# A change to a kernel

A Trainium2 kernel in raw Bass. Each change is traced through the code before it is run; then its result is given, and at the end why.

## The inputs

From the reference program:

~~~python
D_MODEL = 1024
BATCH = 1
SEQ = 256
DEPTH = 2
N_META = 16
DN_HEADS = 4
DN_DK = 128
DN_DV = 128
DN_KEY = DN_HEADS * DN_DK
DN_VAL = DN_HEADS * DN_DV
CONV_W = 4
CHUNK = 64
SA_HEADS = 8
SA_DH = 64
SA_W = SA_HEADS * SA_DH
IDX_HEADS = 8
IDX_DH = 64
K_MAX = 256
Q_BLOCK = 128
ROPE_THETA = 10000.0
MIX_W = DN_VAL + SA_W
N_GROUPS = 4
EXP_PER_GROUP = 8
N_EXPERTS = N_GROUPS * EXP_PER_GROUP
TOP_K_IN_GROUP = 2
D_EXPERT = 256
DEEPNORM_ALPHA = (2.0 * DEPTH) ** 0.25
DEEPNORM_BETA = (8.0 * DEPTH) ** -0.25
SPLIT_SIZES = (DN_KEY, DN_KEY, DN_VAL, DN_VAL, DN_HEADS, DN_HEADS,
               SA_W, SA_W, SA_W, IDX_HEADS * IDX_DH, IDX_DH, IDX_HEADS)
SPLIT_POINTS = tuple(int(s) for s in np.cumsum(SPLIT_SIZES)[:-1])
D_IN_PROJ = int(sum(SPLIT_SIZES))
VALUE_COLS = (2, 8)
F32 = jnp.float32
MEM_LEN = 256
NSA_HEADS = 8
NSA_GROUPS = 2
NSA_HEAD_DIM = 64
CMP_BLOCK = 32
CMP_STRIDE = 16
CMP_HIDDEN = 4 * NSA_HEAD_DIM
SEL_BLOCK = 64
N_SEL = 16
WINDOW = 512
GLA_HEADS = 4
def setup_inputs(seed=0):
    out = dict(first_inputs(seed))
    for name, value in second_inputs(seed + 1).items():
        if name != "x":
            out[name + "_2"] = value
    return out
def setup_inputs(seed=0):
    import zlib
    import numpy as np
    out = dict(_drawn_inputs(seed))
    spreads = {}
    factors = {'dn_norm_g': 5.228,
     'b_grp': 5.007,
     'b_rtr': 4.242,
     'ln_mix_2': 5.64,
     'b_merge_2': 8.0,
     'nsa_q_norm_2': 8.0,
     'nsa_k_norm_2': 8.0,
     'cmp_pe_2': 29.596,
     'gla_b_gate_2': 8.0,
     'gla_norm_2': 8.0,
     'mem_norm_2': 8.0,
     'mem_q_norm_2': 8.0,
     'mem_k_norm_2': 8.0,
     'ln_mlp_2': 3.414}
    for name, (base, spread) in spreads.items():
        noise = np.random.default_rng([zlib.crc32(name.encode()), seed]).standard_normal(out[name].shape)
        drawn = base * np.exp(spread * noise) if base else spread * noise
        out[name] = jnp.asarray(drawn.astype(out[name].dtype))
    for name, factor in factors.items():
        out[name] = (out[name] * factor).astype(out[name].dtype)
    return out
~~~

## The kernel

This version passes the check below. Parts that the changes do not touch are left out, as marked.

~~~python
from contextlib import ExitStack
import numpy as np
import concourse.bass as bass
from concourse import mybir
F32 = mybir.dt.float32
I32 = mybir.dt.int32
ALU = mybir.AluOpType
ACT = mybir.ActivationFunctionType
AX = mybir.AxisListType
P = 128
D = 1024
KT = D // P
# ... lines 13 to 15 left out
T = SEQ + N_META
TILES = [(0, 16), (16, 128), (144, 128)]
# ... lines 18 to 37 left out
        before = self.last_in_slot[slot]
# ... lines 39 to 46 left out
        before = self.chunks[name][2]
        return None if before is None else (self.used, before)
def constants():
    i = np.arange(P)
    c = {}
    c["ident"] = np.eye(P)
# ... lines 53 to 60 left out
    c["causal"] = np.stack([(t[None, :] <= (t0 + i)[:, None]) for t0, _ in TILES], 1)
# ... lines 62 to 83 left out
    def others(self, names):
        return [name for name in self.arrays if name not in names]
AHEAD = 3
def load_ahead(nc, m, A, l, chunks=range(AHEAD)):
    w_in = A["w_in"].rearrange("l (k p) n -> l p k n", p=P)
    for c in chunks:
        w = m.W[:, c, :].rearrange("p (k n) -> p k n", k=KT)
        nc.sync.dma_start(w, w_in[l, :, :, 512 * c:512 * c + 512]).then_inc(m.ahead[c], 16)
def projection_time(n):
    if n < 12:
        return 4.0 * n
    if n < 15:
        return 48.0 + 2.0 * (n - 12)
    if n < 28:
# ... lines 98 to 104 stand in the diff
    W, ring, ps = m.W, m.ring, m.ps
    plan = [("conv", f"in{c}", 128 * j, 4 * c + j) for c in range(3) for j in range(4)]
    plan += [("bai", "in8", 0, j) for j in range(3)]
    plan += [("rope", "in8", 16, 0)]
    plan += [("rope", "in7", 128 * j, 1 + j) for j in range(4)]
    plan += [("rope", "in4", 128 * j, 5 + j) for j in range(4)]
    plan += [("rope", "in5", 128 * j, 9 + j) for j in range(4)]
    plan += [("sv", "in6", 0, j) for j in range(3)]
    plan += [("z", "in3", 128 * j, j) for j in range(4)]
    taker = {"conv": "act", "z": "act", "rope": "act", "sv": "act", "bai": "dve"}
    rope_dst = [m.ikT[:, :]] + [x[:, j, :] for x in (m.iqT, m.sqT, m.skT) for j in range(4)]
    turned = [(m.ikT[:, :].unsqueeze(1), 1), (m.iqT[:, :, :], 5), (m.sqT[:, :, :], 9), (m.skT[:, :, :], 13)]
    def taken(n):
        who = taker[plan[n][0]]
        return (S["proj_by_act"] if who == "act" else S["proj_by_dve"]), sum(taker[p[0]] == who for p in plan[:n + 1])
    def on_sync(sp):
# ... lines 121 to 137 left out
        def load(name):
# ... lines 139 to 147 left out
            elif name == "in8":
# ... lines 149 to 156 left out
        def swap(r):
            x, landed = turned[r]
# ... lines 159 to 177 left out
    def on_tensor(pe):
        last_chunk = None
        for n, (kind, chunk, c0, idx) in enumerate(plan):
            if n == 2:
                pe.wait_ge(S["params_loaded"], 16 * 6)
                nc.tensor.transpose(ps[7][:, 0:81], m.prm[0:81, :], m.ident[0:81, 0:81]).then_inc(S["params_turned"], 1)
# ... lines 184 to 195 left out
            for k in range(KT):
                st = dict(start=(k == 0), stop=(k == KT - 1))
                if kind == "sv":
                    t0, nt = TILES[idx]
                    mm = nc.tensor.matmul(bank[0:nt, 0:512], m.hT[:, k, t0:t0 + nt], w[:, k, :], **st)
                elif kind == "bai":
                    t0, nt = TILES[idx]
# ... lines 203 to 208 left out
    def on_scalar(act):
# ... lines 210 to 213 left out
        for n, (kind, chunk, c0, idx) in enumerate(plan):
            if kind != "bai":
# ... lines 216 to 218 left out
                if kind == "conv":
                    if idx >= 3:
                        act.wait_ge(S["conv"], idx - 2)
                    nc.scalar.activation(m.xpad[:, idx % 3, 3:3 + T], src[:, 0:T], ACT.Copy).then_inc(S["proj_by_act"], 1)
                    convs.append(idx)
                elif kind == "z":
                    nc.scalar.activation(m.zT[:, idx, :], src[:, 0:T], ACT.Copy).then_inc(S["proj_by_act"], 1)
                elif kind == "rope":
                    nc.scalar.activation(rope_dst[idx], src[:, 0:T], ACT.Copy).then_inc(S["proj_by_act"], 1)
                    act.drain().then_inc(S["rope_in"], 1)
                else:
                    nt = TILES[idx][1]
                    nc.scalar.activation(m.sv[0:nt, idx, :], src[0:nt, 0:512], ACT.Copy).then_inc(S["proj_by_act"], 1)
# ... lines 232 to 235 left out
    def on_vector(dve):
# ... lines 237 to 240 left out
        for n, (kind, chunk, c0, idx) in enumerate(plan):
            if kind == "conv":
                yield projection_time(n) + 4.2
                dve.wait_ge(S["proj_by_act"], idx + 1)
# ... lines 245 to 257 left out
            elif kind == "rope" and idx in (0, 4, 8, 12):
                yield projection_time(n) + 7.0
                r = idx // 4
                x, landed = turned[r]
# ... lines 262 to 271 left out
            elif kind == "bai":
                yield projection_time(n) + 2.0
                dve.wait_ge(S["proj"], n + 1)
                nt = TILES[idx][1]
# ... lines 276 to 280 left out
def delta_rule(nc, m, S, ctx):
    ps = m.ps
# ... lines 283 to 316 left out
    def end_time(c, k):
        return level_time(c, steps(TILES[c][1]) + 1) + k
    def earlier(c, extra):
        return sum(steps(TILES[b][1]) + extra for b in range(c % 2, c, 2))
# ... lines 321 to 325 left out
    def on_tensor(pe):
# ... lines 327 to 334 left out
        streams = [chunk_on_tensor(pe, c, t0, n) for c, (t0, n) in enumerate(TILES)]
# ... lines 336 to 341 left out
    def chunk_on_tensor(pe, c, t0, n):
# ... lines 343 to 357 left out
        for h in range(H):
            nc.tensor.transpose(lo[0:n, h * P:(h + 1) * P], k4[:, h, t0:t0 + n], m.ident[:, :])
        for h in range(H):
            mm = nc.tensor.transpose(hi[0:n, h * P:(h + 1) * P], v4[:, h, t0:t0 + n], m.ident[:, :])
# ... lines 362 to 371 left out
        for h in range(H):
            nc.tensor.transpose(lo[0:n, h * P:h * P + n], b.L[0:n, h, 0:n], m.ident[0:n, 0:n])
        for h in range(H):
            mm = nc.tensor.transpose(hi[0:n, h * P:h * P + n], b.A[0:n, h, 0:n], m.ident[0:n, 0:n])
# ... lines 376 to 415 left out
    def on_scalar(act):
# ... lines 417 to 434 left out
        yield from together([chunk_on_scalar(act, c, t0, n) for c, (t0, n) in enumerate(TILES)])
# ... lines 436 to 443 left out
    def chunk_on_scalar(act, c, t0, n):
# ... lines 445 to 455 left out
        nc.scalar.activation(b.AT[0:n, :, 0:n], b4(b.hi, n, n), ACT.Copy)
        q = earlier(c, 0)
        for v in range(1, steps(n) + 1):
            yield level_time(c, v + 0.25)
            act.wait_ge(S[f"d_LX{s}"], q + v)
            nc.scalar.activation(b.Pm[0:n, :, 0:n], b4(b.lo, n, n), ACT.Copy)
# ... lines 462 to 464 left out
        nc.scalar.activation(b.wT[:, :, 0:n], b4(b.lo, P, n), ACT.Copy)
        nc.scalar.activation(b.u[0:n, :, :], b4(b.hi, n), ACT.Copy)
# ... lines 467 to 474 left out
        nc.scalar.activation(oT[:, :, t0:t0 + n], b4(b.lo, P, n), ACT.Copy)
        act.drain().then_inc(S["d_oT"], 1)
    def on_vector(dve):
# ... lines 478 to 502 left out
        yield from together([chunk_on_vector(dve, c, t0, n) for c, (t0, n) in enumerate(TILES)])
# ... lines 504 to 512 left out
    def chunk_on_vector(dve, c, t0, n):
# ... lines 514 to 547 left out
        idn = over_heads(m.ident[0:n, 0:n], n, n)
# ... lines 549 to 585 left out
RANK_START = {1: 80.0, 2: 97.3}
ATTEND_START = {1: 115.0, 2: 155.0}
def sparse_attention(nc, m, S, ctx):
    ps = m.ps
    NH = 8
    def sb(name, shape):
        return ctx.enter_context(nc.sbuf_tensor(name, shape, F32))
    score = sb("s_score", [P, T])
    work = sb("s_work", [P, T])
    top = sb("s_top", [P, 8])
    keep = sb("s_keep", [P, T])
    bias = sb("s_bias", [P, 2, T])
    mx = sb("s_mx", [P, NH])
    den = sb("s_den", [P, NH])
    M = N_META
    short = sb("s_short", [M, 2, NH, M])
    short_bias = sb("s_short_bias", [M, M])
    short_mx = sb("s_short_mx", [M, 2, NH])
# ... lines 604 to 647 stand in the diff
                for h in range(NH):
                    mm = nc.tensor.matmul(ps[6 + h % 2][0:M, h // 2 * M:h // 2 * M + M], m.sqT[half(h), h // 2, 0:M], m.skT[half(h), h // 2, 0:M], start=True, stop=True)
                mm.then_inc(S["s_short_logit"], 1)
                yield at + 17
                pe.wait_ge(S["s_short_prob"], 1)
                for h in range(NH):
                    mm = nc.tensor.transpose(ps[6][0:M, M * h:M * h + M], short[:, 0, h, :], m.ident[0:M, 0:M])
                mm.then_inc(S["s_short_pT"], 1)
                yield at + 19
                pe.wait_ge(S["proj_by_act"], 12 + 13 + 1)
                pe.wait_ge(S["s_short_pT_sb"], 1)
# ... lines 659 to 689 stand in the diff
            ns = t0 + n
            for h in range(NH):
                q = (c - 1) * NH + h
                yield RANK_START[c] + 1.2 * h + 0.6
                act.wait_ge(S["s_idx"], q + 1)
                if q >= 2:
                    act.wait_ge(S["s_acc"], q - 1)
                nc.scalar.activation(rel[0:n, h % 2, 0:ns], ps[6 + h % 2][0:n, 0:ns], ACT.Relu, scale=0.125).then_inc(S["s_rel"], 1)
        for c in (1, 2):
            t0, n = TILES[c]
            ns = t0 + n
            at = ATTEND_START[c]
            a = c - 1
            yield at + 11
            act.wait_ge(S["s_max"], a + 1)
            for h in range(NH):
                yield at + 11 + 0.75 * h
                nc.scalar.activation(lg[0:n, h, 0:ns], lg[0:n, h, 0:ns], ACT.Exp, bias=mx[0:n, h:h + 1],
                                     accum_out=den[0:n, h:h + 1])
                if a == 0 and h == 4:
                    act.wait_ge(S["s_short_in"], 1)
                    nc.scalar.activation(short[:, 0, :, :], short[:, 0, :, :], ACT.Exp).then_inc(S["s_short_exp"], 1)
            act.drain().then_inc(S["s_exp"], 1)
            yield at + 18
            act.wait_ge(S["s_den"], a + 1)
            for h in range(NH):
                yield at + 18 + 0.5 * h
                nc.scalar.activation(lg[0:n, h, 0:ns], lg[0:n, h, 0:ns], ACT.Copy, scale=den[0:n, h:h + 1])
                if a == 0 and h == 1:
                    act.wait_ge(S["s_short_pT"], 1)
                    nc.scalar.activation(short[:, 1, :, :], ps[6][0:M, 0:NH * M].rearrange("s (h t) -> s h t", h=NH), ACT.Copy).then_inc(S["s_short_pT_sb"], 1)
                if a == 0 and h == 6:
# ... lines 722 to 737 stand in the diff
            t0, n = TILES[c]
            ns = t0 + n
            at = RANK_START[c]
            caus = m.causal[0:n, c, 0:ns]
            mask = bias[0:n, c - 1, 0:ns]
            for h in range(NH):
                q = (c - 1) * NH + h
                yield at + 1.2 * h + 1.0
                dve.wait_ge(S["s_rel"], q + 1)
                wi = m.bai[0:n, c, 8 + h:9 + h]
                if h == 0:
                    nc.vector.tensor_scalar(score[0:n, 0:ns], rel[0:n, 0, 0:ns], wi, None, ALU.mult)
                else:
                    nc.vector.scalar_tensor_tensor(score[0:n, 0:ns], rel[0:n, h % 2, 0:ns], wi, score[0:n, 0:ns], ALU.mult, ALU.add)
                dve.drain().then_inc(S["s_acc"], 1)
            yield at + 10.5
            nc.vector.tensor_scalar(mask, caus, -1.0, BIG, ALU.add, ALU.mult)
            nc.vector.tensor_tensor(score[0:n, 0:ns], score[0:n, 0:ns], caus, ALU.mult)
            dve.drain()
            nc.vector.tensor_tensor(work[0:n, 0:ns], score[0:n, 0:ns], mask, ALU.add)
            dve.drain()
            for r in range(TOP_K // 8):
                yield at + 10.6 + 0.8 * r
                nc.vector.max(top[0:n, :], work[0:n, 0:ns])
                dve.drain()
                nc.vector.match_replace(work[0:n, 0:ns], top[0:n, :], work[0:n, 0:ns], -3 * BIG)
                dve.drain()
            yield at + 17.1
            nc.vector.scalar_tensor_tensor(keep[0:n, 0:ns], work[0:n, 0:ns], -2 * BIG, caus, ALU.is_lt, ALU.mult)
            dve.drain()
            nc.vector.tensor_scalar(mask, keep[0:n, 0:ns], -1.0, BIG, ALU.add, ALU.mult)
            dve.drain()
        yield ATTEND_START[1] - 1
        nc.vector.tensor_scalar(short_bias[:, :], m.causal[0:M, 0, 0:M], -1.0, BIG, ALU.add, ALU.mult)
        dve.drain()
        for c in (1, 2):
            t0, n = TILES[c]
            ns = t0 + n
            at = ATTEND_START[c]
            a = c - 1
            mask = bias[0:n, a, 0:ns]
            for h in range(NH):
# ... lines 780 to 786 stand in the diff
            dve.drain()
            nc.vector.tensor_reduce(mx[0:n, :], lg[0:n, :, 0:ns], AX.X, ALU.max)
            dve.drain()
            nc.vector.tensor_scalar(mx[0:n, :], mx[0:n, :], -1.0, None, ALU.mult)
            dve.drain().then_inc(S["s_max"], 1)
            if a == 0:
                yield at + 12
                dve.wait_ge(S["s_short_logit"], 1)
                w = short[:, 0, :, :]
                for y in range(2):
                    nc.vector.scalar_tensor_tensor(w[:, y:NH:2, :], ps[6 + y][0:M, 0:NH // 2 * M].rearrange("s (h t) -> s h t", h=NH // 2), 0.125,
                                                   short_bias[:, :].unsqueeze(1).to_broadcast([M, NH // 2, M]), ALU.mult, ALU.add)
                dve.drain()
                nc.vector.tensor_reduce(short_mx[:, 0, :], w, AX.X, ALU.max)
                dve.drain()
                nc.vector.tensor_tensor(w, w, short_mx[:, 0, :].unsqueeze(2).to_broadcast([M, NH, M]), ALU.subtract)
                dve.drain().then_inc(S["s_short_in"], 1)
                yield at + 15.5
# ... lines 805 to 809 left out
                nc.vector.tensor_tensor(w, w, short_mx[:, 1, :].unsqueeze(2).to_broadcast([M, NH, M]), ALU.mult)
                dve.drain().then_inc(S["s_short_prob"], 1)
            yield at + 17
# ... lines 813 to 819 left out
def together(streams):
    order = [next(s, None) for s in streams]
    while any(o is not None for o in order):
        at, i = min((o, i) for i, o in enumerate(order) if o is not None)
        yield at
# ... lines 825 to 849 left out
        mm = nc.tensor.matmul(mean_bank[:, 0:T], m.mean_w[:, :], m.hT[:, k, :], start=(k == 0), stop=(k == KT - 1))
# ... lines 851 to 881 left out
def mix_and_route(nc, m, l, A, S):
    W, ring, ps = m.W, m.ring, m.ps
    with ExitStack() as ctx:
# ... lines 885 to 890 left out
        lg = sb("r_logits", [P, 3, 36])
# ... lines 892 to 894 left out
        col = sb("r_col", [P, 3, 6])
# ... lines 896 to 904 left out
        with nc.Block() as block:
# ... lines 906 to 923 left out
            def _(pe):
# ... lines 925 to 940 left out
                for k in range(KT):
                    pe.wait_ge(S["n1_done"], k + 1)
                    for c, (t0, n) in enumerate(TILES):
                        mm = nc.tensor.matmul(ps[2 + c][:, 0:36], m.hT[:, k, t0:t0 + P], m.w_route[:, k, :], start=(k == 0), stop=(k == KT - 1))
                mm.then_inc(S["r_logit"], 1)
                for c, (t0, n) in enumerate(TILES):
                    for y in range(2):
# ... lines 948 to 950 left out
                        for k in range(4):
                            mm = nc.tensor.transpose(ps[q % 2][0:n, k * P:(k + 1) * P], m.hT[:, 4 * y + k, t0:t0 + n], m.ident[:, :])
                        mm.then_inc(S["r_rows"], 1)
                pe.wait_ge(S["r_masks"], 1)
                for c, (t0, n) in enumerate(TILES):
# ... lines 956 to 963 left out
                for c, (t0, n) in enumerate(TILES):
                    for b in range(c + 1):
                        rows = TILES[b][1]
# ... lines 967 to 974 left out
            def _(act):
                on_act(act)
                def copy_rows(q):
                    nt = TILES[q // 2][1]
                    act.wait_ge(S["r_rows"], q + 1)
                    rows = m.rowsH[0:nt, q // 2, :].rearrange("t (k p) -> t p k", k=KT)[:, 64 * (q % 2):64 * (q % 2) + 64, :]
                    nc.scalar.activation(rows, ps[q % 2][0:nt, :].rearrange("t (p k) -> t p k", k=KT), ACT.Copy).then_inc(S["r_rows_sb"], 1)
# ... lines 982 to 989 left out
            def _(dve):
# ... lines 991 to 995 left out
                for c in range(3):
                    nc.vector.tensor_tensor(lg[:, c, :], ps[2 + c][:, 0:36], m.rows[:, 8:44], ALU.add)
                dve.drain()
                nc.vector.tensor_reduce(col[:, :, 0:1], lg[:, :, 0:4], AX.X, ALU.max)
# ... lines 1000 to 1004 left out
                nc.vector.tensor_tensor(r[:, :, 0:4], lg[:, :, 0:4], over(col[:, :, 0:1], 4), ALU.is_equal)
                nc.vector.tensor_tensor(ex[:, :, 0:4], lg[:, :, 0:4], over(col[:, :, 0:1], 4), ALU.subtract)
# ... lines 1007 to 1009 left out
                nc.vector.tensor_reduce(col[:, :, 1:2], r[:, :, 0:4], AX.X, ALU.max)
                dve.drain()
                nc.vector.tensor_tensor(r[:, :, 4:8], r[:, :, 0:4], over(col[:, :, 1:2], 4), ALU.is_equal)
# ... lines 1013 to 1016 left out
                nc.vector.tensor_tensor(experts_of(el[:, :, :]), experts_of(lg[:, :, 4:36]), g48, ALU.mult)
# ... lines 1018 to 1020 left out
                for s in range(2):
                    x = x8[:, :, 8 * s:8 * s + 8]
                    best, first, top = x8[:, :, 16:24], x8[:, :, 24 + 8 * s:32 + 8 * s], col[:, :, 2 + s:3 + s]
# ... lines 1024 to 1029 left out
                    nc.vector.tensor_reduce(col[:, :, 4:5], best, AX.X, ALU.max)
                    dve.drain()
                    nc.vector.tensor_tensor(first, best, over(col[:, :, 4:5], 8), ALU.is_equal)
# ... lines 1033 to 1036 left out
                nc.vector.tensor_tensor(ex[:, :, 4:5], col[:, :, 3:4], col[:, :, 2:3], ALU.subtract)
# ... lines 1038 to 1044 left out
                nc.vector.tensor_reduce(col[:, :, 5:6], ex[:, :, 0:4], AX.X, ALU.add)
                dve.drain()
                nc.vector.scalar_tensor_tensor(col[:, :, 5:6], ex[:, :, 4:5], 1.0, col[:, :, 5:6], ALU.add, ALU.mult)
                dve.drain()
                nc.vector.reciprocal(val[:, :, 2:3], col[:, :, 5:6])
# ... lines 1050 to 1087 left out
def experts(nc, m, l, A, S):
    ring, ps = m.ring, m.ps
    NB_ROW = MAX_GROUPS * BLOCKS_GROUP
    G = BLOCKS_GROUP
    with ExitStack() as ctx:
# ... lines 1093 to 1114 left out
        with nc.Block() as block:
# ... lines 1116 to 1133 left out
            def _(pe):
                n = later(pe)
                def gather(count):
                    pe.wait_ge(S["e_sel"], count)
                    for d in range(KT):
                        o = ps[d // 4][:, (d % 4) * P:(d % 4 + 1) * P]
                        for c, (t0, nt) in enumerate(TILES):
# ... lines 1141 to 1161 left out
                def turn(g):
                    pe.wait_ge(S["e_hid"], g + 1)
                    for f in range(2):
                        mm = nc.tensor.transpose(ps[3][:, f * P:(f + 1) * P], hid[:, f * P:(f + 1) * P], m.ident[:, :])
                    mm.then_inc(S["e_turn"], 1)
# ... lines 1167 to 1180 left out
                for v in range(4):
                    for c, (t0, nt) in enumerate(TILES):
                        mm = nc.tensor.matmul(ps[4 + v][:, t0:t0 + nt], spread[0:nt, c, v, :], m.ident[0:nt, 0:nt], start=True, stop=True)
                mm.then_inc(S["r_token_row"], 1)
                with pe.Fori(0, n) as g:
                    gather(g + 2)
                    turn(g)
# ... lines 1188 to 1190 left out
                turn(n)
# ... lines 1192 to 1204 left out
            def _(act):
                n = later(act)
                def copy_tokens(g):
                    act.wait_ge(S["e_gather0"], g + 1)
                    nc.scalar.activation(hs[:, 0:4, :], ps[0][:, :].rearrange("p (k s) -> p k s", k=4), ACT.Copy)
# ... lines 1210 to 1214 left out
                def results(g):
                    act.wait_ge(S["e_down"], g + 1)
                    act.wait_ge(S["e_part"], g * KT + KT)
                    for h in range(2):
                        nc.scalar.activation(y[:, 512 * h:512 * h + 512], ps[4 + h][:, :], ACT.Copy)
# ... lines 1220 to 1230 left out
            def _(dve):
# ... lines 1232 to 1260 left out
                def turned(g):
                    dve.wait_ge(S["e_turn"], g + 1)
                    nc.vector.tensor_copy(hidT[:, :, :], ps[3][:, 0:2 * P].rearrange("p (f s) -> p f s", f=2))
                    dve.drain().then_inc(S["e_hidT"], 1)
# ... lines 1265 to 1278 left out
                for c, (t0, nt) in enumerate(TILES):
# ... lines 1280 to 1295 left out
                with dve.Fori(0, n) as g:
                    copy_tokens(g + 1)
                    turned(g)
# ... lines 1299 to 1303 left out
                turned(n)
# ... lines 1305 to 1312 left out
SEMS1 = """params_loaded params_turned params_copied rows_loaded proj proj_by_act proj_by_dve rope_in rope_swapped rope_out conv conv_silu
# ... lines 1314 to 1317 left out
s_idx s_rel s_acc s_logit s_logit_sb s_max s_exp s_den s_prob s_pT s_pT_sb s_pv s_out
# ... lines 1319 to 1329 left out
def first_block(nc, ps, xT, A, x, meta):
    with ExitStack() as ctx:
# ... lines 1332 to 1338 left out
        m.ps, m.xT = ps, xT
        constant = Constants(nc, ctx, C)
        K = constant.buffers
        m.ident, m.ones, m.mean_w, m.cum = K["ident"], K["ones"], K["mean_w"], K["cum"]
        m.incl, m.level0, m.levelsT = K["incl"], K["level0"], K["levelsT"]
        m.causal, m.cos, m.sin = K["causal"], K["cos"], K["sin"]
        m.rank4, m.rank8, m.before, m.count, m.slot_id = K["rank4"], K["rank8"], K["before"], K["count"], K["slot_id"]
# ... lines 1346 to 1356 left out
        turned, copied, constants_in = sem("turned"), sem("copied"), sem("constants_in")
        with nc.sbuf_tensor("x_tok", [P, 3, D], F32) as xt, nc.Block() as block:
            @block.sync
            def _(sp):
# ... lines 1361 to 1363 left out
                constant.load(["ident"], start)
                load_ahead(nc, m, A, 0, (0,))
                constant.load(constant.others(["ident"]), constants_in)
# ... lines 1367 to 1369 left out
            def _(pe):
                pe.wait_ge(start, 64)
                for k in range(KT):
                    if k >= 4:
                        pe.wait_ge(copied, k - 3)
                    for c, (t0, n) in enumerate(TILES):
                        mm = nc.tensor.transpose(m.ps[k % 4][:, t0:t0 + n], xt[0:n, c, k * P:(k + 1) * P], m.ident[0:n, 0:n])
                    mm.then_inc(turned, 1)
            @block.vector
            def _(dve):
                nc.vector.memset(m.eps5[:, :], 1e-5)
                nc.vector.memset(m.eps6[:, :], 1e-6)
                for k in range(KT):
                    dve.wait_ge(turned, k + 1)
# ... lines 1384 to 1388 left out
        S = signals
        with nc.Fori(0, DEPTH) as l:
            with nc.sbuf_tensor("mixT", [P, 8, T], F32) as m.mixT:
                with ExitStack() as lay:
# ... lines 1393 to 1397 left out
                    m.sqT = lsb("sqT", [P, 4, T])
                    m.skT = lsb("skT", [P, 4, T])
                    m.iqT = lsb("iqT", [P, 4, T])
                    m.ikT = lsb("ikT", [P, T])
                    m.sv = lsb("sv", [P, 3, 512])
                    room = m.xT[:, :, :].rearrange("p k t -> p (k t)")
                    m.rope_tmp = room[:, 0:4 * T].rearrange("p (j t) -> p j t", j=4)
                    m.xpad = room[:, 4 * T:4 * T + 3 * (3 + T)].rearrange("p (j t) -> p j t", j=3)
# ... lines 1406 to 1435 left out
def constants2():
    i = np.arange(P)
    c = {"ident": np.eye(P), "mean_w": np.full((P, P), 1.0 / D), "mean128": np.full((P, P), 1.0 / P)}
# ... lines 1439 to 1468 left out
class Loads:
    def __init__(self, ring, items):
        self.ring, self.items, self.at = ring, items, 0
    def upto(self, sp, name):
        while True:
            n, dmas = self.items[self.at]
# ... lines 1475 to 1480 left out
            self.at += 1
# ... lines 1482 to 1485 left out
def weights2(nc, m, l, A, ring):
# ... lines 1487 to 1498 left out
    for at, name in enumerate(CHUNKS2):
        s = at if at < 12 else at + 2
# ... lines 1501 to 1505 left out
        elif name == "nkw":
            dmas = [(view(KT)[:, :, 0:280], w_in[l, :, :, 1024:1304]), (view(KT)[:, :, 280:296], w_in[l, :, :, IN2["glow"]:IN2["glow"] + 16])]
        elif name in columns:
            dmas = [(view(KT), w_in[l, :, :, columns[name]:columns[name] + 512])]
        elif name == "br0":
            w = view(4)
            dmas = [(w[0:64, :, :], br0[l, 0, 0, :, :, :]), (w[64:128, :, :], br0[l, 0, 1, :, :, :])]
        else:
# ... lines 1514 to 1516 left out
            elif kind == "cmp":
                dmas = [(view(16), cmp1[l, x, :, :, :])]
            elif kind == "br":
                dmas = [(view(4), br[l, x, :, :, :])]
            elif kind == "wo":
                dmas = [(view(KT), w_out[l, :, :, 512 * x:512 * x + 512])]
            elif kind == "mu":
# ... lines 1524 to 1608 left out
def products(nc, m, l, A, S, loads):
    ring, ps, W, F = m.ring, m.ps, m.W, m.products
# ... lines 1611 to 1632 left out
    def on_tensor(pe):
# ... lines 1634 to 1641 left out
        nc.tensor.transpose(ps[7][:, 0:87], m.prm[0:87, :], m.ident[0:87, 0:87]).then_inc(S["params_turned"], 1)
# ... lines 1643 to 1753 left out
    def on_scalar(act):
# ... lines 1755 to 1762 left out
        def copy(key, dst, rows=P, cols=S2):
            act.wait_ge(S["f_mm"], done(key))
            nc.scalar.activation(dst, bank(key)[0:rows, 0:cols], ACT.Copy).then_inc(S["f_act"], 1)
# ... lines 1766 to 1799 left out
        def gate(b, n, dst):
            act.wait_ge(S["f_mm"], done(("gate", b, n)))
            nc.scalar.activation(dst, bank(("gate", b, n))[:, 0:S2], ACT.Tanh, bias=m.half[:, KT * b + n:KT * b + n + 1], scale=0.5).then_inc(S["f_act"], 1)
# ... lines 1803 to 1814 left out
    def on_vector(dve):
# ... lines 1816 to 1819 left out
        nc.vector.tensor_scalar(m.half[:, :], m.prmT[:, 8:32], 0.5, None, ALU.mult)
# ... lines 1821 to 1891 left out
def heads2(nc, m, S, room):
    ps, F = m.ps, m.products
    take = Room(room)
# ... lines 1895 to 1905 left out
    def on_tensor(pe):
# ... lines 1907 to 1919 left out
        for x in range(2):
            for e in range(2):
                mm = nc.tensor.transpose(B[0][:, (2 * x + e) * 32:(2 * x + e) * 32 + NC2], gl[:, x, e * P:(e + 1) * P], m.ident[0:NC2, 0:NC2])
# ... lines 1923 to 1941 left out
    def on_scalar(act):
# ... lines 1943 to 1961 left out
        nc.scalar.activation(hidT, B[0][:, 0:128].rearrange("p (x e n) -> p x e n", x=2, e=2)[:, :, :, 0:NC2], ACT.Copy, scale=0.5)
# ... lines 1963 to 1965 left out
        nc.scalar.activation(kq[:, 0, :], B[1][:, 0:N_CMP], ACT.Copy)
# ... lines 1967 to 2028 left out
def native_sparse(nc, m, S, ctx, room):
    ps, F = m.ps, m.products
    def sb(name, shape):
        return ctx.enter_context(nc.sbuf_tensor(name, shape, F32))
    take = Room(room)
    p, pT, pcT = take(4, 2, S2), take(2, 4, P), take(4, P)
# ... lines 2035 to 2044 left out
    def on_tensor(pe):
        for u, (c, g) in enumerate(GROUP):
            hs = slice(64 * g, 64 * g + 64)
            ns = P * (c + 1)
# ... lines 2049 to 2058 left out
            for r in range(4):
# ... lines 2060 to 2062 left out
                elif u and r == 0:
                    pe.wait_ge(S["n_pT_sb"], 4 * u)
                qh = qk[hs, r, c * P:(c + 1) * P]
                nc.tensor.matmul(B[r % 2][:, 0:ns], qh, qk[hs, 4, 0:ns], start=True, stop=True)
                nc.tensor.matmul(B[r % 2][:, S2:S2 + ns], qh, qk[hs, 5, 0:ns], start=True, stop=True).then_inc(S["n_logit"], 1)
            yield order(u, 9)
            pe.wait_ge(S["n_prob"], u + 1)
            for r in range(4):
                mm = nc.tensor.transpose(cmp_bank[0:N_CMP, r * P:(r + 1) * P], pc[:, r, :], m.ident[:, :])
            mm.then_inc(S["n_pcT"], 1)
            for r in range(4):
# ... lines 2074 to 2077 left out
                for y in range(2):
                    for j in range(c + 1):
                        mm = nc.tensor.transpose(B[r % 2][:, (2 * y + j) * P:(2 * y + j + 1) * P], p[:, r, y, j * P:(j + 1) * P], m.ident[:, :])
# ... lines 2081 to 2086 left out
                for y, v in ((0, m.vs), (1, m.vwg)):
                    for j in range(c + 1):
                        nc.tensor.matmul(o, v[:, j, hs], pT[:, r % 2, 2 * y + j, :], start=(y == 0 and j == 0), stop=False)
                nc.tensor.matmul(o, m.vcmp[:, hs], pcT[0:N_CMP, r, :], start=False, stop=True).then_inc(S["n_pv"], 1)
    def on_scalar(act):
# ... lines 2092 to 2095 left out
        for u, (c, g) in enumerate(GROUP):
            ns = P * (c + 1)
            for r in range(4):
                yield order(u, 5.6 + 0.5 * r)
                act.wait_ge(S["n_max"], u + 1)
                for y in range(2):
                    nc.scalar.activation(p[:, r, y, 0:ns], p[:, r, y, 0:ns], ACT.Exp, bias=mx[:, r, y:y + 1], scale=0.125,
# ... lines 2103 to 2105 left out
            for r in range(4):
# ... lines 2107 to 2111 left out
                if c:
                    i = nc.scalar.activation(pT[:, r % 2, :, :], B[r % 2][:, :].rearrange("p (j q) -> p j q", q=P), ACT.Copy)
                else:
                    i = nc.scalar.activation(pT[:, r % 2, 0:4:2, :], B[r % 2][:, :].rearrange("p (j q) -> p j q", q=P)[:, 0:4:2, :], ACT.Copy)
# ... lines 2116 to 2119 left out
            nc.scalar.activation(m.o_nsa[hs, :, c * P:(c + 1) * P], out_bank[hs, :].rearrange("p (r q) -> p r q", r=4), ACT.Copy).then_inc(S["n_out"], 1)
    def on_vector(dve):
# ... lines 2122 to 2125 left out
        for u, (c, g) in enumerate(GROUP):
            ns = P * (c + 1)
            for r in range(4):
                yield order(u, r + 0.3)
                dve.wait_ge(S["n_logit"], 4 * u + r + 1)
                nc.vector.tensor_tensor(p[:, r, :, 0:ns], B[r % 2][:, :].rearrange("p (y s) -> p y s", y=2)[:, :, 0:ns],
                                        m.causal_bias[:, c, 0:ns].unsqueeze(1).to_broadcast([P, 2, ns]), ALU.add).then_inc(S["n_bias"], 1)
# ... lines 2133 to 2138 left out
            for r in range(0, 4, 2):
                yield order(u, 4.3 + 0.2 * r)
                nc.vector.tensor_reduce(mx[:, r:r + 2, 0:2], p[:, r:r + 2, :, 0:ns], AX.X, ALU.max)
# ... lines 2142 to 2161 left out
            for r in range(4):
                yield order(u, 8.3 + 0.15 * r)
                nc.vector.tensor_tensor(p[:, r, :, 0:ns], p[:, r, :, 0:ns], den[:, r, 0:2].unsqueeze(2).to_broadcast([P, 2, ns]), ALU.mult)
# ... lines 2165 to 2170 left out
def memory2(nc, m, S, ctx, room):
    ps, F = m.ps, m.products
# ... lines 2173 to 2177 left out
    take = Room(room)
    pT, p = take(2, 2, P), take(4, S2)
# ... lines 2180 to 2185 left out
    def turn_bank(h):
        return B[2] if h % 2 == 0 else B[1]
    def on_tensor(pe):
# ... lines 2189 to 2200 left out
        for c in range(2):
# ... lines 2202 to 2211 left out
            for h in range(4):
# ... lines 2213 to 2217 left out
                for j in range(2):
                    mm = nc.tensor.transpose(turn_bank(h)[:, j * P:(j + 1) * P], p[:, h, j * P:(j + 1) * P], m.ident[:, :])
# ... lines 2220 to 2222 left out
                for j in range(2):
                    mm = nc.tensor.matmul(B[0][:, h * P:(h + 1) * P], v[:, j, h * P:(h + 1) * P], pT[:, h % 2, j, :], start=(j == 0), stop=(j == 1))
                mm.then_inc(S["m_pv"], 1)
    def on_scalar(act):
# ... lines 2227 to 2249 left out
        for c in range(2):
# ... lines 2251 to 2259 left out
            nc.scalar.activation(m.o_mem[:, :, c * P:(c + 1) * P], B[0][:, :].rearrange("p (h q) -> p h q", h=4), ACT.Copy).then_inc(S["m_out"], 1)
    def on_vector(dve):
# ... lines 2262 to 2269 left out
        for c in range(2):
# ... lines 2271 to 2283 left out
            for h in range(4):
# ... lines 2285 to 2289 left out
                nc.vector.tensor_copy(pT[:, h % 2, :, :], turn_bank(h)[:, 0:256].rearrange("p (j q) -> p j q", j=2)).then_inc(S["m_pT_sb"], 1)
    return on_tensor, on_scalar, on_vector
def gated_linear(nc, m, S, room):
    ps, F = m.ps, m.products
    take = Room(room)
# ... lines 2295 to 2365 left out
    def on_scalar(act):
# ... lines 2367 to 2372 left out
        for u, (f, t) in enumerate(UNITS):
# ... lines 2374 to 2380 left out
            if t == 1:
                for a in range(2):
                    yield order(u, 5.3 + 0.1 * a)
                    act.wait_ge(S["g_far"], 2 * f + a + 1)
                    nc.scalar.activation(att[:, 2 * f + a, 2, :], B[a][:, 0:P], ACT.Copy, scale=0.125)
                act.drain().then_inc(S["g_far_sb"], 1)
        for h in range(4):
            yield END + 2 + 2 * h
            act.wait_ge(S["g_o"], h + 1)
            nc.scalar.activation(oT[:, h, :], B[h % 2][:, 0:S2], ACT.Copy).then_inc(S["g_o_sb"], 1)
# ... lines 2391 to 2457 left out
class Room:
    def __init__(self, room):
        self.room, self.at = room, 0
    def __call__(self, *shape):
        n = int(np.prod(shape))
        flat = self.room[:, self.at:self.at + n]
        self.at += n
# ... lines 2465 to 2467 left out
def mixers2(nc, m, l, A, S, loads):
    with ExitStack() as ctx:
# ... lines 2470 to 2491 left out
        m.half = sb("b_half", [P, 24])
# ... lines 2493 to 2498 left out
        memory = memory2(nc, m, S, ctx, room_g)
# ... lines 2500 to 2514 left out
    ring, ps, W = m.ring, m.ps, m.W
# ... lines 2516 to 2639 left out
def second_block(nc, ps, xT, A, out):
    with ExitStack() as ctx:
# ... lines 2642 to 2647 left out
        m.ps, m.xT = ps, xT
        constant = Constants(nc, ctx, C, "2")
        K = constant.buffers
        m.ident, m.mean_w, m.mean128, m.mean64 = K["ident"], K["mean_w"], K["mean128"], K["mean64"]
# ... lines 2652 to 2672 left out
        with nc.sbuf_tensor("mem_tok", [P, 2, D], F32) as mt, nc.Block() as block:
            @block.sync
            def _(sp):
                sp.dma_start(mt[:, :, :], A["mem_2"].rearrange("a (t p) d -> p (a t) d", p=P)).then_inc(mem_loaded, 16)
                constant.load(["ident", "mean_w"], mem_loaded)
                load_params2(nc, m, A, 0)
                load_memory_weights(nc, m, A, 0, 0, 0)
                constant.load(constant.others(["ident", "mean_w"]), constants_in)
# ... lines 2681 to 2684 left out
            def _(pe):
                pe.wait_ge(mem_loaded, 48)
                for k in range(KT):
                    if k >= 4:
                        pe.wait_ge(mem_copied, k - 3)
                    for t in range(2):
                        mm = nc.tensor.transpose(m.ps[k % 4][:, t * P:(t + 1) * P], mt[:, t, k * P:(k + 1) * P], m.ident[:, :])
# ... lines 2692 to 2716 left out
        S = signals
# ... lines 2718 to 2725 left out
        turned, copied, stored = sem("out_turned"), sem("out_copied"), sem("stored")
        with nc.sbuf_tensor("out_tok", [P, 2, D], F32) as ot, nc.Block() as block:
            @block.tensor
            def _(pe):
                for i in range(4):
                    t, half = i // 2, i % 2
                    for k in range(4):
                        mm = nc.tensor.transpose(m.ps[i][:, k * P:(k + 1) * P], m.xT[:, 4 * half + k, t * P:(t + 1) * P], m.ident[:, :])
                    mm.then_inc(turned, 1)
            @block.vector
            def _(dve):
                for i in range(4):
                    dve.wait_ge(turned, i + 1)
# ... lines 2739 to 2752 left out
def program(nc, A, out):
    with ExitStack() as ctx:
        ps = [ctx.enter_context(nc.psum_tensor(f"bank{i}", [P, 512], F32)) for i in range(8)]
        xT = ctx.enter_context(nc.sbuf_tensor("xT", [P, KT, SEQ], F32))
# ... lines 2757 to 2772 left out
~~~

## The check

Each version is built for the chip and then run in the instruction-level simulator with its race detector on. The run must end, and the outputs must be finite and agree with the reference within bounds. A version can fail by a data race, a semaphore race, a deadlock, NaN or inf, wrong values, a read of memory that it has not written, or a refusal by the build. The simulator fills memory that was never written with NaN and refuses most reads of bytes that still belong to an earlier tile.

## Change 1, to the kernel above

~~~diff
--- before.py
+++ after.py
@@ -98,7 +98,7 @@
         return 54.0 + 4.0 * (n - 15)
     if n < 31:
         return 112.0 + 12.0 * (n - 28)
-    return 150.0 + 9.0 * (n - 31)
+    return 150.0 + 8.0 * (n - 31)
 def projections(nc, m, l, A, S):
     w_in = A["w_in"].rearrange("l (k p) n -> l p k n", p=P)
     w_out = A["w_out"].rearrange("l (k p) n -> l p k n", p=P)
@@ -604,44 +604,50 @@
     room, at = m.W[:, SLOTS - 1, :], NH * T
     lg = room[:, 0:at].rearrange("p (h t) -> p h t", h=NH)
     rel = room[:, at:at + 2 * T].rearrange("p (h t) -> p h t", h=2)
-    pT = room[:, at + 2 * T:at + 2 * T + 6 * P].rearrange("p (h j t) -> p h j t", h=2, j=3)
+    pT = room[:, at:at + 12 * P].rearrange("p (h j t) -> p h j t", h=4, j=3)
     assert TILES[0] == (0, M) and M <= TOP_K
     def half(h):
         return slice(64 * (h % 2), 64 * (h % 2) + 64)
     def turn_bank(a, h):
         return ps[0] if a and h % 2 else ps[6]
+    def turned(a, p):
+        return 4 * a + (2 * p + 2 if a else p + 1)
+    def turn_time(a, p):
+        return ATTEND_START[a + 1] + 23 + 4.4 * p
     def on_tensor(pe):
         for c in (1, 2):
             t0, n = TILES[c]
             ns = t0 + n
-            for h in range(NH):
+            for h in range(0, NH, 2):
                 q = (c - 1) * NH + h
                 yield RANK_START[c] + 1.2 * h
                 if q == 0:
                     pe.wait_ge(S["rope_out"], 2)
                     pe.wait_ge(S["d_ln"], 6)
-                if q >= 2:
-                    pe.wait_ge(S["s_rel"], q - 1)
-                nc.tensor.matmul(ps[6 + h % 2][0:n, 0:ns], m.iqT[half(h), h // 2, t0:t0 + n], m.ikT[half(h), 0:ns],
-                                 start=True, stop=True).then_inc(S["s_idx"], 1)
+                else:
+                    pe.wait_ge(S["s_rel"], q)
+                for x in range(2):
+                    nc.tensor.matmul(ps[6 + x][0:n, 0:ns], m.iqT[half(x), h // 2, t0:t0 + n], m.ikT[half(x), 0:ns],
+                                     start=True, stop=True).then_inc(S["s_idx"], 1)
         for c in (1, 2):
             t0, n = TILES[c]
             ns = t0 + n
             at = ATTEND_START[c]
             a = c - 1
-            for h in range(NH):
+            for h in range(0, NH, 2):
                 q = a * NH + h
                 yield at + h
                 if q == 0:
                     pe.wait_ge(S["rope_out"], 4)
                     pe.wait_ge(S["s_rel"], 2 * NH)
-                if a and h < 2:
-                    pe.wait_ge(S["s_pT_sb"], NH)
+                elif h == 0:
+                    pe.wait_ge(S["s_pT_sb"], turned(0, 3))
                     pe.wait_ge(S["s_out"], 1)
-                if h >= 2:
-                    pe.wait_ge(S["s_logit_sb"], q - 1)
-                nc.tensor.matmul(ps[6 + h % 2][0:n, 0:ns], m.sqT[half(h), h // 2, t0:t0 + n], m.skT[half(h), h // 2, 0:ns],
-                                 start=True, stop=True).then_inc(S["s_logit"], 1)
+                else:
+                    pe.wait_ge(S["s_logit_sb"], q)
+                for x in range(2):
+                    nc.tensor.matmul(ps[6 + x][0:n, 0:ns], m.sqT[half(x), h // 2, t0:t0 + n], m.skT[half(x), h // 2, 0:ns],
+                                     start=True, stop=True).then_inc(S["s_logit"], 1)
             if a == 0:
                 yield at + 9.5
                 pe.wait_ge(S["s_logit_sb"], NH)
@@ -659,31 +665,40 @@
                 for h in range(NH):
                     mm = nc.tensor.matmul(ps[7][half(h), h // 2 * M:h // 2 * M + M], m.sv[0:M, 0, h * 64:(h + 1) * 64], short[:, 1, h, :], start=True, stop=True)
                 mm.then_inc(S["s_short_pv"], 1)
-            for h in range(NH):
-                q = a * NH + h
-                yield at + 23 + 2.2 * h
-                if h == 0:
-                    pe.wait_ge(S["s_prob"], a + 1)
-                if a == 0 and h:
-                    pe.wait_ge(S["s_pT_sb"], q)
-                if a and h == 1:
-                    pe.wait_ge(S["proj_by_act"], 12 + 13 + 3 + 4)
-                if a and h >= 2:
-                    pe.wait_ge(S["s_pT_sb"], q - 1)
-                for j in range(c + 1):
-                    s0, w = TILES[j]
-                    mm = nc.tensor.transpose(turn_bank(a, h)[0:w, j * P:j * P + n], lg[0:n, h, s0:s0 + w], m.ident[0:n, 0:n])
-                mm.then_inc(S["s_pT"], 1)
-                yield at + 24.5 + 2.2 * h
-                if q == 0:
+            def turn(p):
+                for x in range(2):
+                    if p == 0 and x == 0:
+                        pe.wait_ge(S["s_prob"], a + 1)
+                    if p and (a or x == 0):
+                        pe.wait_ge(S["s_pT_sb"], turned(a, p - 1) - (1 - x) * a)
+                    if a and p == 0 and x:
+                        pe.wait_ge(S["proj_by_act"], 12 + 13 + 3 + 4)
+                    for j in range(c + 1):
+                        s0, w = TILES[j]
+                        col = (j if a else 2 * j + x) * P
+                        mm = nc.tensor.transpose(turn_bank(a, x)[0:w, col:col + n], lg[0:n, 2 * p + x, s0:s0 + w], m.ident[0:n, 0:n])
+                    if a or x:
+                        mm.then_inc(S["s_pT"], 1)
+            def values(p):
+                if a == 0 and p == 0:
                     pe.wait_ge(S["proj_by_act"], 12 + 13 + 3)
                     pe.wait_ge(S["s_short_out"], 1)
-                pe.wait_ge(S["s_pT_sb"], q + 1)
+                pe.wait_ge(S["s_pT_sb"], turned(a, p))
                 for j in range(c + 1):
                     w = TILES[j][1]
-                    mm = nc.tensor.matmul(ps[7][half(h), h // 2 * P:h // 2 * P + n], m.sv[0:w, j, h * 64:(h + 1) * 64],
-                                          pT[0:w, h % 2, j, 0:n], start=(j == 0), stop=(j == c))
+                    for x in range(2):
+                        h = 2 * p + x
+                        mm = nc.tensor.matmul(ps[7][half(x), p * P:p * P + n], m.sv[0:w, j, h * 64:(h + 1) * 64],
+                                              pT[0:w, x + 2 * (p % 2), j, 0:n], start=(j == 0), stop=(j == c))
                 mm.then_inc(S["s_pv"], 1)
+            for p in range(NH // 2):
+                yield turn_time(a, p)
+                turn(p)
+                if p:
+                    yield turn_time(a, p) + 0.5
+                    values(p - 1)
+            yield turn_time(a, NH // 2)
+            values(NH // 2 - 1)
     def on_scalar(act):
         for c in (1, 2):
             t0, n = TILES[c]
@@ -722,16 +737,21 @@
                     act.wait_ge(S["s_short_pv"], 1)
                     nc.scalar.activation(m.mixT[:, 4:8, 0:M], ps[7][:, 0:4 * M].rearrange("p (h t) -> p h t", h=4), ACT.Copy).then_inc(S["s_short_out"], 1)
             act.drain().then_inc(S["s_prob"], 1)
-            for h in range(NH):
-                q = a * NH + h
-                yield at + 23.9 + 2.2 * h
-                act.wait_ge(S["s_pT"], q + 1)
-                if q >= 2:
-                    act.wait_ge(S["s_pv"], q - 1)
-                nc.scalar.activation(pT[:, h % 2, 0:c + 1, 0:n], turn_bank(a, h)[:, 0:(c + 1) * P].rearrange("p (j t) -> p j t", j=c + 1)[:, :, 0:n],
-                                     ACT.Copy).then_inc(S["s_pT_sb"], 1)
+            for p in range(NH // 2):
+                yield turn_time(a, p) + 1.2
+                if p >= 2:
+                    act.wait_ge(S["s_pv"], 4 * a + p - 1)
+                if a == 0:
+                    act.wait_ge(S["s_pT"], turned(a, p))
+                    nc.scalar.activation(pT[:, 2 * (p % 2):2 * (p % 2) + 2, 0:2, 0:n], ps[6][:, :].rearrange("p (j x t) -> p x j t", x=2, j=2)[:, :, :, 0:n],
+                                         ACT.Copy).then_inc(S["s_pT_sb"], 1)
+                else:
+                    for x in range(2):
+                        act.wait_ge(S["s_pT"], turned(a, p) - 1 + x)
+                        nc.scalar.activation(pT[:, x + 2 * (p % 2), :, 0:n], turn_bank(a, x)[:, 0:3 * P].rearrange("p (j t) -> p j t", j=3)[:, :, 0:n],
+                                             ACT.Copy).then_inc(S["s_pT_sb"], 1)
             yield at + 42
-            act.wait_ge(S["s_pv"], a * NH + NH)
+            act.wait_ge(S["s_pv"], 4 * a + 4)
             nc.scalar.activation(m.mixT[:, 4:8, t0:t0 + n], ps[7][:, :].rearrange("p (h t) -> p h t", h=4)[:, :, 0:n], ACT.Copy).then_inc(S["s_out"], 1)
     def on_vector(dve):
         for c in (1, 2):
@@ -780,7 +800,7 @@
                 q = a * NH + h
                 yield at + h + 0.6
                 if a and h == 0:
-                    dve.wait_ge(S["s_pT"], NH)
+                    dve.wait_ge(S["s_pT"], turned(0, 3))
                 dve.wait_ge(S["s_logit"], q + 1)
                 nc.vector.scalar_tensor_tensor(lg[0:n, h, 0:ns], ps[6 + h % 2][0:n, 0:ns], 0.125, mask, ALU.mult, ALU.add).then_inc(S["s_logit_sb"], 1)
             yield at + 9
~~~

### Trace

1. Hunks in order.
   - `projection_time` for n ≥ 31: step 9 becomes 8. This is the merge key of the four z projections.
   - `pT` moves to `room[:, at:at + 12 * P]` with four head slots.
   - New helpers are `turned` and `turn_time`.
   - Index and logit matmuls are issued in pairs into `ps[6]` and `ps[7]`, with waits on `s_rel` and `s_logit_sb`.
   - The per-head transpose and value loop becomes `turn(p)`/`values(p)`. It touches `ps[6]`, `ps[0]`, `ps[7]`, `s_pT`, `s_pT_sb` and `s_pv`.
   - The scalar copies into `pT` are per pair for a=0 and per head for a=1. The final wait is `4 * a + 4`.
   - The vector wait on `s_pT` becomes `turned(0, 3)`.

2. Space. T = 272, so `at` = 2176. `lg` is 0:2176, `rel` is 2176:2720 and `pT` is 2176:3712. The slot is viewed elsewhere as 8 × 512 = 4096 floats, so it fits, but `pT` now overlays `rel`.
   Can a live `rel` be overwritten? The last `rel` read is the vector's q = 15 step, drained into `s_acc`. The vector reaches `s_max` only later in the same stream, behind drains. The scalar engine passes `act.wait_ge(S["s_max"], a + 1)` before any exponential, hence before the first `pT` copy. No ranking work follows attention in either generator, so the overlay is ordered.

3. Ranking pairs.
   - q=0 carries the `rope_out` and `d_ln` waits. q=2 waits `s_rel` ≥ 2, so both banks have been read. q=8 waits 8 and q=14 waits 14.
   - Each matmul increments `s_idx`, and the scalar's `q + 1` still matches.
   - On merge times, the relu of q−1 sits at 1.2h − 0.6 and the PE pair at 1.2h, so the producer is issued earlier.
   - The two matmuls use row tiles 0 and 64 but write different banks, which avoids the hazard the Trainium skill's PSUM page gives for different row tiles in one bank.

4. Logit pairs.
   - a=0, q=0 waits `s_rel` ≥ 16. h=2 waits `s_logit_sb` ≥ 2 and h=6 waits 6.
   - a=1, h=0 waits `s_pT_sb` ≥ 4 and `s_out` ≥ 1. These cover the last readers of bank 6 (pair 3's copy) and bank 7 (the output copy). h=2 waits 10, meaning q = 8 and 9 are read.
   - The vector step for h−1 is at at + h − 0.4, before PE's at + h.

5. Counts for a=0. `turned(0, p)` = p + 1 gives 1 to 4.
   - `s_pT`: `if a or x` increments once per pair, giving 1 to 4.
   - `s_pT_sb`: one copy per pair, giving 1 to 4.
   - `s_pv`: once per pair, giving 1 to 4.
   - PE order is turn0, turn1 (waits copy 0), values0 (≥ 1), turn2 (≥ 2), values1 (≥ 2), turn3 (≥ 3), values2, values3 (≥ 4).
   - Scalar copy 2 waits `s_pv` ≥ 1, which is values0, already queued before turn3. Copy 3 waits 2, which is values1, also before turn3. No cycle appears.
   - `pT` slots alternate 0–1 and 2–3, and the `s_pv` wait closes their reuse.

6. Counts for a=1. `turned(1, p)` = 6, 8, 10, 12.
   - `s_pT` and `s_pT_sb` each increment twice per pair, from 4.
   - turn(1): x=0 waits 6 − 1 = 5, the bank 6 copy. x=1 waits 6, the `ps[0]` copy.
   - Copies wait `s_pT` ≥ 5 and 6 for p=0, and 11 and 12 for p=3.
   - p=2 waits `s_pv` ≥ 5, the first a=1 values. p=3 waits 6. The end wait is 8.
   - Copies p=0 and p=1 reuse all four slots. The scalar already passed `s_pv` ≥ 4 before the first `s_out`.

7. Bank 6 contents for a=0. Columns are (2j + x)·128, filling 512. The view `"p (j x t) -> p x j t"` gives [128, 2, 2, 128], matching the destination.
   For j=0 only 16 rows are transposed, so is 16–127 of columns 0:256 unwritten when copied? Ranking c=2 wrote `ps[6][0:128, 0:272]`, so those bytes are stale but written. Columns 256:512 get all 128 rows from j=1. `values` reads only `0:w`, so stale rows never reach a product.
   For a=1 the copies read `0:3 * P`, where j=1 and j=2 fill all rows. The older contents of `ps[0]` rows 16–127, columns 0:128, come from work in left-out lines, and the removed copy read the same range.

8. Interleaved groups in `ps[7]`. The new loop runs x inside j, so two groups are open together with `start=(j == 0)` on each. Would the second start clear the first group's bits? x=0 writes partitions 0–63 and x=1 writes 64–127. The skill's PSUM page says the clearing covers the bank only on the quadrants written, and that groups in different quadrants are independent. Earlier pairs' bits are cleared too, but their sums are already complete. The one increment sits on the last matmul, and the TensorE page gives program-order completion.
   Before first use, `s_short_out` ≥ 1 covers the short reader of bank 7. For a=1 the chain through `s_prob` covers the logit reads.

9. Merge order around z. z is n = 31..34, now at 150, 158, 166 and 174.
   - For a=1, turn(0) at 178 waits `proj_by_act` ≥ 32 inside the same stretch. PE issued z34 at 174.
   - The scalar's z34 copy is at 174 plus an offset that is left out. The pair copy at 179.2 needs x=1, hence that z copy. Formerly z34 was at 177 plus the offset, before head 1's copy at 181.1, which bounds the offset near 4.1. Now that means at most 178.1, before 179.2.
   - The z32 matmul at 158 follows the a=1 logits at 155, which wait on `s_out`. The scalar issues `s_out` at 157, before z32's copy.
   - values3 of a=0 is keyed 155.6, ahead of the logits in the same generator, and the scalar's wait at 157 is later.
   - `proj_by_act` ≥ 28 is now needed at 142.9 rather than 139.5, which is looser.

10. Vector overwrite of `lg` for a=1. `dve.wait_ge(S["s_pT"], turned(0, 3))` = 4 is reached only by pair 3's last transpose, after every a=0 read of `lg`. `turn` and `values` capture `a`, `c` and `n`, and run within the same trip, so the closures see the right values. Operands remain SBUF into PE, PSUM into ACT, fp32.

11. Weighing. Every printed count agrees with its increments, and no cycle or unordered bank access was found. What stays unseen is any left-out wait on `s_pv` or `s_pT_sb` with the old totals of 16, and the scalar offset for z. The riskiest new access is `pT` over `rel`, closed by `act.wait_ge(S["s_max"], a + 1)`. Next is the paired accumulation in bank 7, closed by `half(x)` placing the groups in separate quadrants. The forecast is a pass.

Verdict before the run: it passes the check (chance of passing: 88 in 100).

### Result

The version passed the check. It also gave the right result on a Trainium2 chip.

## Why change 1 passed

A near version read memory that it had not written, or went out of bounds:

~~~text
RuntimeError: Attempt to read data for psum tensor bank6 (id: 7) accessed memory that's partially uninitialized
~~~

From that version to this one:

~~~diff
--- before.py
+++ after.py
@@ -99,5 +99,5 @@
     if n < 31:
         return 112.0 + 12.0 * (n - 28)
-    return 150.0 + 9.0 * (n - 31)
+    return 150.0 + 8.0 * (n - 31)
 def projections(nc, m, l, A, S):
     w_in = A["w_in"].rearrange("l (k p) n -> l p k n", p=P)
@@ -676,5 +676,5 @@
                     for j in range(c + 1):
                         s0, w = TILES[j]
-                        col = (2 * x * (1 - a) + j) * P
+                        col = (j if a else 2 * j + x) * P
                         mm = nc.tensor.transpose(turn_bank(a, x)[0:w, col:col + n], lg[0:n, 2 * p + x, s0:s0 + w], m.ident[0:n, 0:n])
                     if a or x:
@@ -744,5 +744,5 @@
                 if a == 0:
                     act.wait_ge(S["s_pT"], turned(a, p))
-                    nc.scalar.activation(pT[:, 2 * (p % 2):2 * (p % 2) + 2, 0:2, 0:n], ps[6][:, :].rearrange("p (x j t) -> p x j t", x=2, j=2)[:, :, :, 0:n],
+                    nc.scalar.activation(pT[:, 2 * (p % 2):2 * (p % 2) + 2, 0:2, 0:n], ps[6][:, :].rearrange("p (j x t) -> p x j t", x=2, j=2)[:, :, :, 0:n],
                                          ACT.Copy).then_inc(S["s_pT_sb"], 1)
                 else:
~~~

The riskiest place is the a = 0 copy that reads all 512 columns and 128 rows of `ps[6]`. Each head's first key tile has only 16 rows (`TILES[0]`), so its transposes leave rows 16 to 127 unwritten. With `col = (j if a else 2 * j + x) * P` those thin blocks sit at columns 0:256. The ranking matmul for c = 2, `ps[6 + x][0:n, 0:ns]` with n = 128 and ns = 272, had already written all rows of columns 0:272. Columns 256:512 get full 128-row blocks from j = 1. The copy therefore reads only written bytes, and the stale rows never enter a product, because `values` takes `pT[0:w, ...]`.

The near version used `col = (2 * x * (1 - a) + j) * P`. This put the second head's thin block at columns 256:384. Ranking covers only up to 272, so rows 16 to 127 of columns 272:384 got no write from the printed code, yet the copy's `"p (x j t) -> p x j t"` view read them. The message names bank6 as "partially uninitialized". Both versions read the whole bank in this copy, and of the bytes that only the near version leaves to older writes, columns 272:384 of rows 16 to 127 are the ones ranking does not cover, so these are the bytes. The rule comes from the message: a read of unwritten PSUM is refused. The 9.0 to 8.0 step in `projection_time` also differs, but does not bear on this message.

The trace in hindsight. The forecast was right. Step 7 decided it: the 2j + x layout, the thin j = 0 blocks, and the c = 2 ranking write of 0:272, which is what separates this version from the near one. Step 9 rested on left-out scalar lines: it inferred a z offset below 4.1 from the passing kernel's 177 against 181.1, and the run ended without deadlock. Step 7 left the earlier writer of `ps[0]` rows 16 to 127 to unseen lines, but a printed one exists: the startup transposes into `m.ps[k % 4][:, t0:t0 + n]` write all 128 rows of columns 0:272 of that bank, and the passing run agrees that the range had been written. The doubt about left-out waits keeping the old totals of 16 is settled too, since the run ended.

To carry over. When transposes of a short tile share a PSUM bank that one wide copy reads, compute which rows and columns each block leaves unwritten and name the earlier write that covers them. Moving a thin block past that write's last column turns a harmless stale read into a refused one.
